# A change to a kernel

A Trainium2 kernel in raw Bass. Each change is traced through the code before it is run; then its result is given, and at the end why.

## The inputs

From the reference program:

~~~python
D_MODEL = 1024
BATCH = 1
SEQ = 256
DEPTH = 2
HEAD_DIM = 64
BRANCH_WIDTH = 512
N_BRANCH = 4
SSM_HEADS = 8
SSM_HEAD_DIM = 64
SSM_INNER = SSM_HEADS * SSM_HEAD_DIM
SSM_GROUPS = 2
SSM_STATE = 128
SSM_CONV = 4
SSM_CHUNK = 256
SSM_CONV_CH = SSM_INNER + 2 * SSM_GROUPS * SSM_STATE
FOX_HEADS = 8
MOBA_HEADS = 8
MOBA_BLOCK = 256
MOBA_TOPK = 3
MOBA_Q_BLOCK = 64
DSA_HEADS = 8
IDX_HEADS = 4
IDX_DIM = 64
DSA_TOPK = 256
Q_BLOCK = 128
ROPE_THETA = 10000.0
FFN_HIDDEN = -(-8 * D_MODEL // (3 * 256)) * 256
EPS = 1e-6
IN_SPLITS = (
    SSM_INNER, SSM_INNER, SSM_GROUPS * SSM_STATE, SSM_GROUPS * SSM_STATE, SSM_HEADS,
    FOX_HEADS * HEAD_DIM, FOX_HEADS * HEAD_DIM, FOX_HEADS * HEAD_DIM, FOX_HEADS,
    MOBA_HEADS * HEAD_DIM, MOBA_HEADS * HEAD_DIM, MOBA_HEADS * HEAD_DIM,
    DSA_HEADS * HEAD_DIM, DSA_HEADS * HEAD_DIM, DSA_HEADS * HEAD_DIM,
    IDX_HEADS * IDX_DIM, IDX_DIM, IDX_HEADS,
)
D_IN = sum(IN_SPLITS)
MEM_LEN = 256
NORM_EPS = 1e-6
def setup_inputs(seed=0):
    out = dict(first_inputs(seed))
    for name, value in second_inputs(seed + 1).items():
        if name != "x":
            out[name + "_2"] = value
    return out
def setup_inputs(seed=0):
    import zlib
    import numpy as np
    out = dict(_drawn_inputs(seed))
    spreads = {}
    factors = {'b_gate': 4.061,
     'mla_norm_q_2': 8.0,
     'mla_norm_kv_2': 5.012,
     'sg_ln_g_2': 3.588,
     'sg_ln_b_2': 8.0,
     'gla_b_gate_2': 5.486,
     'gla_norm_2': 2.746,
     'dn_norm_2': 3.48,
     'norm_xattn_2': 8.0,
     'norm_mem_2': 5.727}
    for name, (base, spread) in spreads.items():
        noise = np.random.default_rng([zlib.crc32(name.encode()), seed]).standard_normal(out[name].shape)
        drawn = base * np.exp(spread * noise) if base else spread * noise
        out[name] = jnp.asarray(drawn.astype(out[name].dtype))
    for name, factor in factors.items():
        out[name] = (out[name] * factor).astype(out[name].dtype)
    return out
~~~

## The kernel

This version passes the check below. Parts that the changes do not touch are left out, as marked.

~~~python
from contextlib import ExitStack
from dataclasses import dataclass
import numpy as np
import concourse.bass as bass
from concourse import mybir
F32 = mybir.dt.float32
F32R = mybir.dt.float32r
BF16 = mybir.dt.bfloat16
I32 = mybir.dt.int32
U32 = mybir.dt.uint32
ALU = mybir.AluOpType
ACT = mybir.ActivationFunctionType
AX_X = mybir.AxisListType.X
P = 128
# ... lines 15 to 22 left out
C_ID, C_U, C_MT, C_MQ, N_CONST = 0, 128, 640, 768, 896
# ... lines 24 to 48 left out
        same = r[:, None] // (2 * b) == r[None, :] // (2 * b)
# ... lines 50 to 93 left out
        self.engine, self.done = engine, done
    def wait_ge(self, sem, n):
        self.engine.wait_ge(sem, n + self.done[sem.name])
# ... lines 97 to 103 left out
GAINED_1 = {
    "wk_ps": 18, "wk_free": 9, "qv_ps": 9,
    "gpost_in": 64, "landed0": 464, "landed1": 496, "landed2": 464, "par_in": 64, "small_in": 64, "sgw_in": 320,
    "w_small": 336, "tr_ps": 8, "full": 42, "half_used": 34, "par_ps": 1, "few_ps": 1, "cum_ps": 1, "cb_ps": 1,
    "xs_ps": 1, "dec_ps": 8, "ix_ps": 1, "y_ps": 1, "qk_ps": 12, "yt_ps": 4, "pt_ps": 6, "o_ps": 6, "pr_ps": 16,
    "out_used": 3, "mix_ps": 2, "dn_ps": 2, "in_ms": 4, "hi_ok": 87, "nhi_ok": 8, "free_a": 42, "spe": 3,
    "silu_ok": 2, "cb_ok": 1, "dec_ok": 8, "ix_rl": 1, "ex_ok": 12, "yt_out": 1, "pt_a": 6, "ot_ok": 6,
    "sig_ok": 2, "yh_ok": 4, "mh_ok": 4, "ssq_ok": 6, "ms_ok": 6, "fg_free": 11, "hh_ok": 11, "xn_ok": 8,
    "nlo_ok": 8, "lo_ok": 87, "pad_ok": 2, "par_ok": 1, "spv": 2, "lcat_ok": 1, "cum_ok": 2, "free_v": 10,
    "rope_ok": 10, "xs_ok": 1, "sc_ok": 2, "msq_ok": 1, "mx_ok": 12, "yt_ok": 1, "pn_ok": 12, "pt_v": 6,
    "isc_ok": 1, "pen_ok": 2, "yl_ok": 4, "pr_free": 16, "mg_ok": 14, "ml_ok": 4, "x_ok": 4, "fu_free": 11,
    "hs_ok": 11, "in_rs": 2, "rstd_ok": 7
}
GAINED_2 = {
    "ix_ps": 14,
# ... lines 119 to 134 stand in the diff
W1 = 512
HID1 = 2816
KH1 = HID1 // P
LEAD = [(0, "z"), (2568, "fv")]
IN1 = [(0, 512, []), (0, 512, []), (2568, 512, []), (2568, 512, [])]
IN1 += [
    (None, P, [("F", 0, 1, "few", 0)]),
# ... lines 142 to 179 left out
def first_block(nc, ctx, sems, n_chain, ps, x, x_in, con, con_in, con_bf, bfc, start, a):
    place = [29056]
    def at(name, shape, dt=F32, offset=None):
        size = int(np.prod(shape[1:])) * (2 if dt == BF16 else 4)
        if offset is None:
            offset = place[0]
            place[0] = (offset + size + 31) // 32 * 32
        return nc.alloc_sbuf_tensor_at("a_" + name, shape, dt, offset=offset)
# ... lines 188 to 191 left out
    ident = con[:, C_ID:C_ID + P]
# ... lines 193 to 201 left out
    base = place[0]
# ... lines 203 to 210 left out
    base = place[0]
# ... lines 212 to 215 left out
    base = place[0]
# ... lines 217 to 220 left out
    base = place[0]
# ... lines 222 to 227 left out
    base = place[0]
# ... lines 229 to 232 left out
    base = place[0]
# ... lines 234 to 268 left out
    ssq_ok, ms_ok, msq_ok, rstd_ok = sem("ssq_ok"), sem("ms_ok"), sem("msq_ok"), sem("rstd_ok")
# ... lines 270 to 274 left out
    dec_ps, dec_ok, sc_ok = sem("dec_ps"), sem("dec_ok"), sem("sc_ok")
# ... lines 276 to 283 left out
    pr_ps, pr_free, mg_ok, mh_ok, ml_ok = (sem(n) for n in ("pr_ps", "pr_free", "mg_ok", "mh_ok", "ml_ok"))
    out_used, mix_ps, half_used = sem("out_used"), sem("mix_ps"), sem("half_used")
    fg_free, fu_free, hh_ok, hs_ok, dn_ps = (sem(n) for n in ("fg_free", "fu_free", "hh_ok", "hs_ok", "dn_ps"))
    sum_a, gate_sum, up_sum = sem("wk_ps"), sem("wk_free"), sem("qv_ps")
# ... lines 288 to 346 left out
    def params(sp_, l):
# ... lines 348 to 350 left out
        row = 0
        for name, n in (("conv_w", 32), ("conv_b", 8), ("ssm_norm", 4), ("b_gate", 32)):
            src = a[name][bass.ds(l, 1)]
            src = src.rearrange("a j (k p) -> (a j k) p", p=P) if name == "conv_w" else \
                src.rearrange("a (k p) -> (a k) p", p=P)
            sp_.dma_start(par[row:row + n, :], src).then_inc(par_in, 16)
            row += n
    def sync(sp_, l, prior, following):
        sp_ = Counting(sp_, earlier(l, 0))
        for h, (k, c, source) in enumerate(parts):
# ... lines 361 to 379 left out
            for r, (name, at_, n, src, issued, _) in enumerate(ROPE):
                if issued == h:
                    t, to = dst[name][:, at_:at_ + n, :], (swap0, swap1)[r % 2][:, 0:n, :]
                    sp_.wait_ge(*freed[unit["in", src, 0]])
                    if r >= 2:
                        sp_.wait_ge(free_v, r - 1)
                    for q in range(4):
                        of = q ^ 1 if n == 2 else (q ^ 1) % 2
                        sp_.dma_start(to[32 * q:32 * q + 32], t[32 * of:32 * of + 32]).then_inc(swap_in[r % 2], 16)
# ... lines 389 to 408 left out
    def params_turn(pe, l, bank):
        Counting(pe, earlier(l, 0)).wait_ge(par_in, 64)
        nc.tensor.transpose(ps[:, bank, 0:NPAR1], par[:, :], ident[0:NPAR1, 0:NPAR1]).then_inc(par_ps, 1)
# ... lines 412 to 448 left out
    def hi_tile(act, l, e, t):
        act = Counting(act, earlier(l, 0))
        for j in range(2):
            act.wait_ge(tr_ps, 4 * e + 2 * t + j + 1)
            nc.scalar.copy(*tile_of(nhi, e, t, j)).then_inc(nhi_ok, 1)
# ... lines 454 to 467 left out
        T = nc.tensor
# ... lines 469 to 859 left out
    def scalar(act, l, prior, following):
# ... lines 861 to 904 left out
        def relus():
            act.wait_ge(ix_ps, 1)
            for t in range(NT):
                w = P * (t + 1)
                for j in range(2):
                    src = ps[:, 4 + 2 * j:6 + 2 * j, t * P:t * P + w]
# ... lines 911 to 1125 left out
    def vector(dve, l, prior, following):
        V = nc.vector
        dve = Counting(dve, earlier(l, 0))
        def link(ins):
            n_chain[0] += 1
            ins.then_inc(dch, 1)
            dve.wait_for(dch, n_chain[0])
# ... lines 1133 to 1272 left out
        def normalise(n, half):
# ... lines 1274 to 1278 left out
            V.tensor_tensor(p_, p_, rinv[:, a:b].unsqueeze(2).broadcast_to([P, 4, w]), ALU.mult).then_inc(pn_ok, 1)
# ... lines 1280 to 1306 left out
        def gated(i):
# ... lines 1308 to 1313 left out
            src = ps[:, 4 + i % 4, :].rearrange("p (b c) -> p b c", b=2)
            gt = gates[:, GATE_SLOT[n] + 2 * m:GATE_SLOT[n] + 2 * m + 2, :]
            out = merged[:, 2 * m:2 * m + 2, :]
            if n == 0:
                V.tensor_tensor(out, src, gt, ALU.mult).then_inc(pr_free, 1)
# ... lines 1319 to 1321 left out
            V.tensor_tensor(rt[:, :, :], src, gt, ALU.mult).then_inc(pr_free, 1)
            dve.wait_ge(pr_free, i + 1)
            V.tensor_tensor(out, out, rt[:, :, :], ALU.add).then_inc(mg_ok, 1)
        def merged_lo(m):
            dve.wait_ge(mh_ok, m + 1)
            V.tensor_tensor(nlo[:, 2 * m:2 * m + 2, :], merged[:, 2 * m:2 * m + 2, :],
                            nhi[:, 2 * m:2 * m + 2, :].bitcast(F32), ALU.subtract).then_inc(ml_ok, 1)
        if prior is None:
            scale_in(dve.engine, l, 0)
            dve.wait_for(first_hi, 1)
            V.tensor_tensor(part(wlo, 0)[:, 0:2, :], part(ring, 0)[:, 0:2, :], part(whi, 0)[:, 0:2, :].bitcast(F32),
                            ALU.subtract).then_inc(first_lo, 1)
            lo_in(dve.engine, l, 0)
            dve.wait_ge(hi_ok, 1)
            V.tensor_tensor(part(wlo, 0)[:, 2:4, :], part(ring, 0)[:, 2:4, :], part(whi, 0)[:, 2:4, :].bitcast(F32),
                            ALU.subtract).then_inc(lo_ok, 1)
# ... lines 1338 to 1431 left out
        for i in range(H_FIN + 2, H_END - 1):
# ... lines 1433 to 1464 left out
            if 0 <= q < KH1 // 2:
                dve.wait_ge(hh_ok, q + 1)
                V.tensor_tensor(hidden_of(hlo, q), hid[:, 2 * q:2 * q + 2, :],
                                hidden_of(hhi, q).bitcast(F32), ALU.subtract).then_inc(hs_ok, 1)
# ... lines 1469 to 1478 left out
    def gpsimd(pool, l, prior, following):
# ... lines 1480 to 1488 left out
        for n, (e, t) in enumerate(((2, 0), (3, 0), (2, 1), (3, 1), (4, 0), (4, 1))):
            pool.wait_ge(ms_ok, n + 1)
# ... lines 1491 to 1523 left out
def second_block(nc, ctx, sems, n_chain, ps, x, con, bfc, a, y):
    place = [29056]
    def at(name, shape, dt=F32, offset=None):
        size = int(np.prod(shape[1:])) * (2 if dt == BF16 else 4)
        if offset is None:
            offset = place[0]
            place[0] = (offset + size + 31) // 32 * 32
        return nc.alloc_sbuf_tensor_at("b_" + name, shape, dt, offset=offset)
# ... lines 1532 to 1535 left out
    def flat(t):
        return t.rearrange("p a b -> p (a b)")
    ident = con[:, C_ID:C_ID + P]
# ... lines 1539 to 1552 left out
    lmask = con2[:, C2_LV:C2_LV + 8 * P].rearrange("p (n i) -> p n i", n=8)
# ... lines 1554 to 1563 left out
    base = top - 12288 - 16384 - 32768
# ... lines 1565 to 1575 left out
    cqk = at("cqk", [P, NT, 384], offset=base + 24576)
    kT = at("kT", [MLA_D, 4, SEQ], offset=base + 28672)
    place[0] = base = top
    big = at("big", [P, 3, KD * SEQ])
    tmp96 = at("tmp96", [MLA_D, 2, SEQ], offset=base)
    keA, keB = at("keA", [P, 4, SEQ], offset=base), at("keB", [P, 4, SEQ], offset=base + 4096)
    l2s, l2r = at("l2s", [P, 4, SEQ], offset=base + 8192), at("l2r", [P, 4, SEQ], offset=base + 12288)
# ... lines 1583 to 1590 stand in the diff
    hhi, hlo = (at(n, [P, SPLITS, 2 * SEQ], F32R, offset=base + i * 6144) for i, n in enumerate(("hhi", "hlo")))
    xm0, gpre = at("xm0", [P, NT, D], offset=base + 12288), at("gpre", [P, D], offset=base + 20480)
    upt = at("upt", [P, 2, 2 * SEQ], offset=base + 12288)
    base = top - 12288 - 16384
    qA = at("qA", [P, 4, P], offset=base)
    xm = probs[:, :, :].rearrange("p (t a) b -> p t (a b)", t=NT)
    base = base + 8192
# ... lines 1598 to 1600 left out
    base = place[0]
# ... lines 1602 to 1621 left out
    ssq_ok, ms_ok, msq_ok, rstd_ok, xn_ok, x_ok = (
        sem(n) for n in ("ssq_ok", "ms_ok", "msq_ok", "rstd_ok", "xn_ok", "x_ok"))
# ... lines 1624 to 1630 left out
    ln_ok, mix_ps, mix_ok = sem("ln_ok"), sem("mix_ps"), sem("mix_ok")
    cum_ps, df_ok, le_ok, lev_ok = sem("cum_ps"), sem("df_ok"), sem("le_ok"), sem("lev_ok")
    s01_ok = sem("s01_ok")
    sa_zero, sa_ps, sa_ok, go_ps, go_ok, sil_ok, hn_ok = (
        sem(n) for n in ("sa_zero", "sa_ps", "sa_ok", "go_ps", "go_ok", "sil_ok", "hn_ok"))
    cum_ok, eg_ok, dec_ps, dec_ok, lt_ok = (sem(n) for n in ("cum_ok", "eg_ok", "dec_ps", "dec_ok", "lt_ok"))
    tk_ps, tk_ok, kk_ps, at_ok = sem("tk_ps"), sem("tk_ok"), sem("kk_ps"), sem("at_ok")
    x0_ps, x0_ok, lm_ok, yy_ps, yy_ok, zz_ps, xx_ok = (
        sem(n) for n in ("x0_ps", "x0_ok", "lm_ok", "yy_ps", "yy_ok", "zz_ps", "xx_ok"))
    u_ps, u_ok, st_ps, st_ok, ks_ps, do_ps = (
        sem(n) for n in ("u_ps", "u_ok", "st_ps", "st_ok", "ks_ps", "do_ps"))
    turn_ps, yh_ok, yl_ok, sig_ok = sem("turn_ps"), sem("yh_ok"), sem("yl_ok"), sem("sig_ok")
    pr_free, mg_ok, mh_ok, ml_ok = sem("pr_free"), sem("mg_ok"), sem("mh_ok"), sem("ml_ok")
    out_used, res_ps, r2_ok = sem("out_used"), sem("res_ps"), sem("r2_ok")
    wk_ps, wk_free, qv_ps, qv_free = sem("wk_ps"), sem("wk_free"), sem("qv_ps"), sem("qv_free")
    xs_ps, xpn_ok, xpt_ok, oh_ok, ol_ok = (
        sem(n) for n in ("xs_ps", "xpn_ok", "xpt_ok", "oh_ok", "ol_ok"))
# ... lines 1648 to 1653 left out
    def cols(src, l, c, n):
        return src[bass.ds(l, 1), :, c:c + n].rearrange("a (k p) c -> p (a k) c", p=P)
    def rows(src, l, r, k, c=None):
        src = src[bass.ds(l, 1), r:r + k * P, :] if c is None else src[bass.ds(l, 1), r:r + k * P, 0:c]
# ... lines 1658 to 1697 left out
    row_pair = [ps[:, 4 + 2 * i:6 + 2 * i, :].rearrange("p b (s i) -> p (b s) i", s=4) for i in range(2)]
# ... lines 1699 to 1718 left out
    def params(sp_, l):
# ... lines 1720 to 1725 left out
        row = 0
        for name, n in (("norm_xattn_2", 8), ("norm_mem_2", 8), ("norm_mlp_2", 8),
                        ("mla_norm_q_2", 2), ("mla_norm_kv_2", 1), ("sg_b_2", 4), ("dn_conv_2", 24)):
            src = a[name][bass.ds(l, 1)]
            if name == "dn_conv_2":
                src = src.rearrange("a j (k p) -> (a j k) p", p=P)
            elif name == "sg_b_2":
                src = src.rearrange("a g p -> (a g) p")
            else:
                src = src.rearrange("a (k p) -> (a k) p", p=P)
            sp_.dma_start(par[row:row + n, :], src).then_inc(par_in, 16)
# ... lines 1737 to 1740 left out
        V = nc.vector
        def link(ins):
            n_chain[0] += 1
            ins.then_inc(dch, 1)
            dve.wait_ge(dch, n_chain[0])
# ... lines 1746 to 1765 left out
    def sync(sp_, l, prior, following):
# ... lines 1767 to 1787 left out
        for h, (_, _, source) in enumerate(parts):
# ... lines 1789 to 1806 left out
            if h == 10:
                sp_.wait_ge(mq_ok, 1)
                for to, src in ((64, 80), (80, 64)):
                    sp_.dma_start(probs[to:to + 16, 0:5, :], qT[src:src + 16, :, :]).then_inc(rope_in, 16)
            if h == 21:
                sp_.wait_ge(kk_ps, 1)
                sp_.dma_start(xm[:, :, :], a["mem_2"].rearrange("a (t p) d -> p (a t) d", p=P)
                              ).then_inc(mem_in, 16)
        if following is None:
            to = y.rearrange("a (t p) d -> p (a t) d", p=P)
            for t, part_, n in ((0, slice(0, D), 1), (1, slice(0, 512), 3), (1, slice(512, D), 4)):
                sp_.wait_for(y_ok, n)
                sp_.dma_start(to[:, t, part_], x[:, t, part_]).then_inc(y_done, 16)
            sp_.wait_for(y_done, 64)
    def params_turn(pe, l, bank):
        Counting(pe, earlier(DEPTH, l)).wait_ge(par_in, 112)
        nc.tensor.transpose(ps[:, bank, 0:NPAR2], par[:, :], ident[0:NPAR2, 0:NPAR2]).then_inc(par_ps, 1)
# ... lines 1824 to 1854 left out
    def hi_in(act, l, t):
        act = Counting(act, earlier(DEPTH, l))
        for j in range(2):
            act.wait_ge(tr_ps, 2 * t + j + 1)
            nc.scalar.copy(*halves_in(nhi, t, j)).then_inc(nhi_ok, 1)
# ... lines 1860 to 1866 left out
    def tensor(pe, l, prior, following):
        T = nc.tensor
# ... lines 1869 to 1956 left out
        def residual_rows(h, i, t):
# ... lines 1958 to 1965 left out
            if i == 3:
                mm.then_inc(res_ps, 1)
            elif t == 1:
                mm.then_inc(out_used, 1)
# ... lines 1970 to 2047 left out
        def spatial_mix():
# ... lines 2049 to 2054 left out
            mm.then_inc(mix_ps, 1)
        def gla_level(j):
# ... lines 2057 to 2064 left out
            for t in range(NT if j else 1):
                for h in range(4):
                    r = slice(32 * h, 32 * h + 32)
# ... lines 2068 to 2075 left out
            mm.then_inc(sa_ps, 1)
        def gla_out():
# ... lines 2078 to 2085 left out
            mm.then_inc(go_ps, 1)
        def b_turn(n):
            b = bank(("turn", n)) if n < 3 else ps[:, 3, :]
            pe.wait_ge(*((o_ok, 1), (mix_ok, 2), (hn_ok, 1), (hn_ok, 2))[n])
            src = uv if n == 1 else ob
            for i in range(2):
                for t in range(NT):
                    mm = T.transpose(b[:, i * SEQ + t * P:i * SEQ + (t + 1) * P],
                                     src[:, t, i * P:(i + 1) * P], ident)
            mm.then_inc(turn_ps, 1)
        def decay_rows():
            pe.wait_ge(sa_ok, 9)
            pe.wait_ge(beta_ok, 1)
            for t in range(NT):
                for h in range(4):
                    s = system(t, h)
                    out = row_pair[0][:, s, :]
                    T.matmul(out, column(lcat[:, t, P + h:P + h + 1], P), upper, start=True, stop=False)
                    T.matmul(out, ident_bf, maskT_bf, start=False, stop=True)
                    mm = T.matmul(row_pair[1][:, s, :], column(beta[:, t, h:h + 1], P), ident,
                                  start=True, stop=True)
            mm.then_inc(dec_ps, 1)
        def kv_turn():
            pe.wait_ge(l2_ok, 1)
            pe.wait_ge(go_ok, 1)
            pe.wait_ge(mix_ok, 1)
            for t in range(NT):
                for b in range(2):
                    T.transpose(ps[:, 2, t * W2 + b * P:t * W2 + (b + 1) * P],
                                dnc[:, 4 + b, t * P:(t + 1) * P], ident)
            for b in range(2):
                mm = T.transpose(ps[:, 3, b * P:(b + 1) * P], dnc[:, 2 + b, 0:P], ident)
            mm.then_inc(tk_ps, 1)
        def key_products():
            pe.wait_ge(l2_ok, 1)
            pe.wait_ge(dec_ok, 1)
            pe.wait_ge(lt_ok, 1)
            for t in range(NT):
                for hb in range(2):
                    for i, blk in enumerate((2 + hb, hb)):
                        for j in range(2):
                            r = slice(64 * j, 64 * j + 64)
# ... lines 2128 to 2174 stand in the diff
            mm.then_inc(u_ps, 1)
        def state():
            pe.wait_ge(u_ok, 1)
            for h in range(4):
                r = slice(64 * (h % 2), 64 * (h % 2) + 64)
                mm = T.matmul(ps[r, 3, (h // 2) * 64:(h // 2 + 1) * 64], kd[:, h * 64:(h + 1) * 64],
                              u[:, 0, h * 64:(h + 1) * 64], start=True, stop=True)
            mm.then_inc(st_ps, 1)
        def state_products():
            pe.wait_ge(st_ok, 1)
            for h in range(4):
                r, hb = slice(64 * (h % 2), 64 * (h % 2) + 64), h // 2
# ... lines 2187 to 2189 left out
            mm.then_inc(ks_ps, 1)
        def delta_out():
# ... lines 2192 to 2196 left out
            mm.then_inc(do_ps, 1)
# ... lines 2198 to 2262 left out
        def cross_qk(h):
            pe.wait_ge(qv_free, h + 1)
            pe.wait_ge(wk_free, 4)
# ... lines 2266 to 2277 left out
        def cross_pv(h):
            pe.wait_ge(xpt_ok, h + 1)
            pe.wait_ge(qv_free, 4 + h + 1)
# ... lines 2281 to 2305 left out
        for i in range(4):
# ... lines 2307 to 2309 left out
            if i == 0:
                pe.wait_ge(pr_free, 16)
            residual_rows(H_OUT2 + i, i, 1)
        for i in range(4):
            h = H_WK + i
            pe.wait_ge(lo_ok, h + 1)
            pe.wait_ge(*((nlo_ok, 8) if i < 2 else (wk_free, i - 1)))
# ... lines 2317 to 2322 left out
        for i in range(8):
            h = H_WQ + i
            pe.wait_ge(lo_ok, h + 1)
            if i >= 2:
                pe.wait_ge(qv_free, i - 1)
# ... lines 2328 to 2334 left out
        for i in range(2):
# ... lines 2336 to 2338 left out
            if i == 0:
                pe.wait_ge(qv_free, 8)
# ... lines 2341 to 2355 left out
        def up_turn(i):
# ... lines 2357 to 2361 left out
            mm.then_inc(turn_ps, 1)
# ... lines 2363 to 2384 left out
        def down_rows(i, t):
# ... lines 2386 to 2398 left out
            if i == 15:
                mm.then_inc(res_ps, 1)
# ... lines 2401 to 2410 left out
    def split_hi(act, l, h, prior):
# ... lines 2412 to 2417 left out
        nc.scalar.copy(part(whi, h), part(ring, h)).then_inc(hi_ok, 1)
    def scalar(act, l, prior, following):
        A = nc.scalar
# ... lines 2421 to 2426 left out
        def squares(e, t, src):
            A.activation(dump[:, t, :], src, ACT.Square, accum_out=ssq[:, e, t:t + 1]).then_inc(ssq_ok, 1)
            n_ssq[0] += 1
            act.wait_ge(ssq_ok, n_ssq[0])
            A.activation(msq[:, e, t:t + 1], ssq[:, e, t:t + 1], ACT.Identity, bias=eps[:, 0:1], scale=1.0 / D
                         ).then_inc(ms_ok, 1)
# ... lines 2433 to 2447 left out
        def evict_cq():
            for t in range(NT):
# ... lines 2450 to 2454 left out
                A.copy(cqk[:, t, :], ps[:, 2 + t, 0:384]).then_inc(cq_out, 1)
        def evict(h, gate_func=ACT.Copy):
            act.wait_ge(full, filled["in", h])
            b = ps[:, unit["in", h] % 2, :]
            if h == FEW2:
                A.copy(qT[64:96, 4, :], b[64:96, 0:SEQ])
                ins = A.copy(fewS[:, :], b[:, 0:SEQ])
            elif h in GATE_AT:
# ... lines 2463 to 2465 left out
            else:
                _, kind, name, at_ = IN2[h]
                to = dst[name]
                if name == "gqk":
                    A.activation(to[:, 0, :], b[:, 0:SEQ], ACT.Copy, scale=32 ** -0.5)
                    ins = A.copy(to[:, 1, :], b[:, SEQ:2 * SEQ])
                elif kind == "F":
                    ins = A.copy(to[:, at_:at_ + 2, :], b.rearrange("p (a b) -> p a b", a=2))
                else:
                    func = ACT.Gelu_apprx_tanh if name == "uv" else ACT.Copy
                    ins = A.activation(to[:, :, at_:at_ + 256], b.rearrange("p (t c) -> p t c", t=NT), func)
# ... lines 2477 to 2484 left out
        def turn_hi(n):
            act.wait_ge(turn_ps, n + 1)
            if n >= 2:
                act.wait_ge(full, filled["br", n - 2, 3])
            b = ps[:, unit["turn", n] % 2, :] if n < 3 else ps[:, 3, :]
            A.copy(ybuf[n % 2][0][:, :, :], b.rearrange("p (a b) -> p a b", a=2)).then_inc(yh_ok, 1)
        def level_exps(g, ke_):
            act.wait_ge(df_ok, g + 1)
            A.activation(ke_[:, :, :], ke_[:, :, :], ACT.Abs).then_inc(le_ok, 1)
# ... lines 2494 to 2513 stand in the diff
        def wk_out(i):
            act.wait_ge(wk_ps, i + 1)
            A.copy(xk[:, 2 * i:2 * i + 2, :], ps[:, 6 + i % 2, :].rearrange("p (a b) -> p a b", a=2)
                   ).then_inc(wk_free, 1)
        def qv_out(i):
            act.wait_ge(qv_ps, i + 1)
# ... lines 2520 to 2523 left out
            else:
                h = i - 4
                ins = A.copy(xv[:, :, h * 256:(h + 1) * 256], b.rearrange("p (t c) -> p t c", t=NT))
            ins.then_inc(qv_free, 1)
# ... lines 2528 to 2533 left out
        def cross_p(h):
            act.wait_ge(pt_ps, 1 + h + 1)
            A.copy(pT[:, 2 * h:2 * h + 2, :], ps[:, 4 + h, :].rearrange("p (a b) -> p a b", a=2)
                   ).then_inc(xpt_ok, 1)
        def cross_hi(h):
            act.wait_ge(o_ps, 1 + h + 1)
            A.copy(nhi[:, 2 * h:2 * h + 2, :], ps[:, 4 + h, :].rearrange("p (a b) -> p a b", a=2)
                   ).then_inc(oh_ok, 1)
        act.wait_ge(par_ok, 1)
        for i in range(1, H_OUT2):
            if i == 2:
                evict_cq()
            if i >= 3 and i - 1 not in BRANCH_AT:
                if i - 1 == 12:
                    act.wait_ge(o_ps, 1)
                if i - 1 == 16:
                    act.wait_ge(turn_ps, 2)
                if i - 1 == 21:
                    act.wait_ge(pr_free, 4)
                if i - 1 == 26:
                    act.wait_ge(pr_free, 8)
# ... lines 2555 to 2564 left out
            if i == 6:
                act.wait_ge(up_q, 1)
                A.activation(qT[:, 0:4, :], L[0:MLA_D, 0:4, :], ACT.Copy, scale=MLA_D ** -0.5)
                A.copy(kT[0:64, :, :], L[0:64, 4:8, :])
                A.copy(mv[:, :, :], ps[:, 2, :].rearrange("p (t c) -> p t c", t=NT)).then_inc(mq_ok, 1)
# ... lines 2570 to 2591 left out
            if i == 11:
                act.wait_ge(pt_ps, 1)
                A.copy(pT[:, 0:4, 0:P], L[:, 0:4, 0:P]).then_inc(pt_a, 1)
# ... lines 2595 to 2604 left out
            if i == 17:
                act.wait_ge(dec_ps, 1)
# ... lines 2607 to 2629 left out
            if i == 31:
                act.wait_ge(pr_free, 12)
# ... lines 2632 to 2658 left out
        for i in range(H_UP + 1, H_END2 - 2):
            if i <= H_DN2:
# ... lines 2661 to 2664 left out
                else:
                    b = 2 * (j % 2)
                    A.copy(hid[:, 2 * j:2 * j + 2, :], ps[:, b:b + 2, 0:SEQ]).then_inc(sum_a, 1)
            hi(i + 2)
            if i == H_UP + 2:
                for j in range(2):
                    act.wait_ge(turn_ps, 5 + j)
# ... lines 2672 to 2677 left out
            if 0 <= q < 16:
# ... lines 2679 to 2681 left out
                A.copy(hidden_of(hhi, q), hid[:, 2 * q:2 * q + 2, :]).then_inc(hh_ok, 1)
# ... lines 2683 to 2705 left out
    def vector(dve, l, prior, following):
        V = nc.vector
        dve = Counting(dve, earlier(DEPTH, l))
        def link(ins):
            n_chain[0] += 1
            ins.then_inc(dch, 1)
            dve.wait_for(dch, n_chain[0])
# ... lines 2713 to 2815 left out
        def cumulated():
# ... lines 2817 to 2821 left out
            V.tensor_tensor(egam[:, 2, :], gam[:, 2, :], gam[:, 0, :], ALU.subtract).then_inc(cum_ok, 1)
# ... lines 2823 to 2855 left out
        def attention_out():
# ... lines 2857 to 2859 left out
            V.tensor_tensor(heads(ob[:, :, :]), ps[:, 2, :].rearrange("p (s c) -> p s c", c=64),
                            rinv[:, :].unsqueeze(2).broadcast_to([P, 8, 64]), ALU.mult).then_inc(o_ok, 1)
        def spatial_gate():
            dve.wait_ge(mix_ps, 1)
# ... lines 2864 to 2870 left out
        def scores(j):
            dve.wait_ge(sa_ps, 4 if j < 4 else 7 if j < 7 else 9)
# ... lines 2873 to 2880 left out
            eye = lmask[:, 7, :].bitcast(U32).unsqueeze(1).broadcast_to([P, 4, P])
            for t in range(NT):
                if j == 4:
                    ins = V.copy_predicated(SaT[:, :, t, :], eye, ps[:, 4:8, c + t * P:c + (t + 1) * P])
                else:
                    w = level(j)[2]
                    mask = second_half(lmask[:, (j if j < 4 else j - 1) - 1, :].bitcast(U32), w)
                    ins = V.copy_predicated(second_half(SaT[:, :, t, :], w),
                                            mask.unsqueeze(1).broadcast_to([P, 4, 64 // w, w]),
# ... lines 2890 to 2897 left out
        def turn_lo(n):
# ... lines 2899 to 2901 left out
            ins = V.tensor_tensor(lo_[:, :, :], b.rearrange("p (a b) -> p a b", a=2),
                                  hi_[:, :, :].bitcast(F32), ALU.subtract)
# ... lines 2904 to 2908 left out
        def head_norm_2(e, gate_):
            dve.wait_ge(rstd_ok, POWER[e, 0])
            link(V.tensor_tensor(heads(ob[:, :, :]), heads(ob[:, :, :]),
                                 rstd[:, e, :].unsqueeze(2).broadcast_to([P, 8, 64]), ALU.mult))
            V.tensor_tensor(ob[:, :, :], ob[:, :, :], gate_[:, :, :], ALU.mult).then_inc(hn_ok, 1)
# ... lines 2914 to 2917 left out
        def gla_result():
            dve.wait_ge(go_ps, 1)
            dve.wait_ge(turn_ps, 1)
            V.tensor_copy(ob[:, :, :], ps[:, 2, :].rearrange("p (t c) -> p t c", t=NT)).then_inc(go_ok, 1)
            dve.wait_ge(go_ok, 1)
        def lower_rows():
            dve.wait_ge(dec_ok, 1)
            V.tensor_tensor(LT[:, :, :], decT[:, :, :], row_pair[1], ALU.mult).then_inc(lt_ok, 1)
        def right_sides():
            dve.wait_ge(tk_ps, 1)
            dve.wait_ge(eg_ok, 1)
            V.tensor_tensor(heads(rv), ps[:, 2, :].rearrange("p (s c) -> p s c", c=64),
                            beta[:, :, :].rearrange("p t h -> p (t h)").unsqueeze(2)
                            .broadcast_to([P, 8, 64]), ALU.mult)
            V.tensor_tensor(kd[:, :].rearrange("p (h c) -> p h c", c=64),
                            ps[:, 3, 0:W2].rearrange("p (h c) -> p h c", c=64),
                            egam[:, 2, :].unsqueeze(2).broadcast_to([P, 4, 64]), ALU.mult).then_inc(tk_ok, 1)
# ... lines 2935 to 2969 stand in the diff
            return v.rearrange("p (b a) -> p b a", b=2).unsqueeze(3).broadcast_to([P, 2, 2, 64])
        kS, qS = (ps[:, 4:6, i * P:(i + 1) * P].rearrange("p a (b c) -> p b a c", b=2) for i in range(2))
        def first_state():
            dve.wait_ge(u_ps, 1)
            V.tensor_copy(u[:, 0, :], ps[:, 2, 0:W2]).then_inc(u_ok, 1)
        def state_out():
            dve.wait_ge(st_ps, 1)
            V.tensor_copy(ssb[:, :], ps[:, 3, 0:P]).then_inc(st_ok, 1)
            link(V.tensor_tensor(rinv[:, 0:4], beta[:, 1, :], egam[:, 1, :], ALU.mult))
        def second_rhs():
            dve.wait_ge(ks_ps, 1)
            link(V.tensor_tensor(by_head(tq[:, 0, :]), kS, per_head(rinv[:, 0:4]), ALU.mult))
            V.tensor_tensor(rv[:, 1, :], rv[:, 1, :], tq[:, 0, :], ALU.subtract).then_inc(st_ok, 1)
            link(V.tensor_tensor(by_head(tq[:, 1, :]), qS, per_head(egam[:, 1, :]), ALU.mult))
        def second_state():
            dve.wait_ge(u_ps, 2)
            V.tensor_copy(u[:, 1, :], ps[:, 2, W2:2 * W2]).then_inc(u_ok, 1)
        def delta_result():
            dve.wait_ge(do_ps, 1)
            dve.wait_ge(turn_ps, 3)
            V.tensor_copy(ob[:, 0, :], ps[:, 3, 0:W2])
            link(V.tensor_tensor(ob[:, 1, :], ps[:, 3, W2:2 * W2], tq[:, 1, :], ALU.add))
        def gated(n, m):
# ... lines 2993 to 3000 left out
            if n == 0:
                V.tensor_tensor(out, b, gt, ALU.mult).then_inc(pr_free, 1)
# ... lines 3003 to 3005 left out
            V.tensor_tensor(lnp[:, :, :], b, gt, ALU.mult).then_inc(pr_free, 1)
            dve.wait_ge(pr_free, i + 1)
            V.tensor_tensor(out, out, lnp[:, :, :], ALU.add).then_inc(mg_ok, 1)
        def merged_lo(m):
            dve.wait_ge(mh_ok, m + 1)
            V.tensor_tensor(nlo[:, 2 * m:2 * m + 2, :], merged[:, 2 * m:2 * m + 2, :],
                            nhi[:, 2 * m:2 * m + 2, :].bitcast(F32), ALU.subtract).then_inc(ml_ok, 1)
        def residual(r, t):
            b = OUT_BANK[t] if r < 2 else 4 + 2 * t
            dve.wait_ge(res_ps, 2 * r + t + 1)
# ... lines 3016 to 3020 left out
            if following is None and t == 1:
                for half, done in ((slice(0, 512), y_ok), (slice(512, D), x_ok)):
# ... lines 3023 to 3037 left out
        def cross_lo(h):
            dve.wait_ge(oh_ok, h + 1)
            V.tensor_tensor(nlo[:, 2 * h:2 * h + 2, :], ps[:, 4 + h, :].rearrange("p (a b) -> p a b", a=2),
                            nhi[:, 2 * h:2 * h + 2, :].bitcast(F32), ALU.subtract).then_inc(ol_ok, 1)
# ... lines 3042 to 3044 left out
        for i in range(2, H_OUT2):
# ... lines 3046 to 3067 left out
            if i == 3:
                mla_scaled()
                dve.wait_ge(sgw_ps, 1)
                V.tensor_tensor(wsT[:, :, :], ps[:, 6, :].rearrange("p (g i) -> p g i", g=4),
                                upper.unsqueeze(1).broadcast_to([P, 4, P]), ALU.mult).then_inc(wsT_ok, 1)
# ... lines 3073 to 3120 left out
                    gated(0, m)
            if i == 21:
                turn_lo(2)
            if 20 <= i <= 25:
                if i == 23:
                    norm_in(2, xm)
                if i == 25:
# ... lines 3128 to 3134 stand in the diff
                state_out()
            if i == 27:
                second_rhs()
            if i == 28:
                delta_result()
                head_norm_1(5)
            if i == 29:
# ... lines 3142 to 3179 left out
        for i in range(H_UP + 1, H_END2 - 1):
            lo(i + 1)
            if i == H_UP + 6:
                dve.wait_ge(ms_ok, 6)
# ... lines 3184 to 3194 left out
            if 0 <= q < 16:
                dve.wait_ge(hh_ok, q + 1)
                V.tensor_tensor(hidden_of(hlo, q), hid[:, 2 * q:2 * q + 2, :],
                                hidden_of(hhi, q).bitcast(F32), ALU.subtract).then_inc(hl_ok, 1)
# ... lines 3199 to 3226 left out
    def gpsimd(pool, l, prior, following):
# ... lines 3228 to 3230 left out
        for n, (e, t, w) in enumerate(POWERS):
# ... lines 3232 to 3234 left out
            if e in (2, 6):
                n_ms[0] += 1
                pool.wait_ge(ms_ok, n_ms[0])
# ... lines 3238 to 3256 left out
def build(nc, a, y):
    with ExitStack() as ctx:
        ps = ctx.enter_context(nc.psum_tensor("ps", [P, 8, 512], F32))
        x = ctx.enter_context(nc.sbuf_tensor("x", [P, NT, D], F32))
        con = ctx.enter_context(nc.sbuf_tensor("con", [P, N_CONST], F32))
# ... lines 3262 to 3326 left out
~~~

## The check

Each version is built for the chip and then run in the instruction-level simulator with its race detector on. The run must end, and the outputs must be finite and agree with the reference within bounds. A version can fail by a data race, a semaphore race, a deadlock, NaN or inf, wrong values, a read of memory that it has not written, or a refusal by the build. The simulator fills memory that was never written with NaN and refuses most reads of bytes that still belong to an earlier tile.

## Change 1, to the kernel above

~~~diff
--- before.py
+++ after.py
@@ -119,16 +119,16 @@
     "gpost_in": 16, "par_in": 112, "landed0": 448, "landed1": 448, "landed2": 480, "sgw_in": 16, "w_small": 48,
     "small_in": 112, "rope_ps": 32, "mem_in": 16, "par_ps": 1, "tr_ps": 16, "cq_ps": 2, "cq_used": 1, "full": 42,
     "sgw_ps": 1, "few_ps": 1, "ct_ps": 1, "up_q": 1, "cum_ps": 1, "l2_ps": 1, "qk_ps": 2, "pt_ps": 5, "o_ps": 5,
-    "mix_ps": 1, "sa_ps": 9, "turn_ps": 6, "go_ps": 1, "dec_ps": 1, "tk_ps": 1, "kk_ps": 1, "x0_ps": 12,
-    "yy_ps": 12, "zz_ps": 12, "u_ps": 2, "st_ps": 1, "ks_ps": 1, "do_ps": 1, "out_used": 6, "res_ps": 6,
+    "mix_ps": 1, "sa_ps": 9, "turn_ps": 6, "go_ps": 1, "dec_ps": 1, "tk_ps": 1, "kk_ps": 1, "x0_ps": 6,
+    "yy_ps": 6, "zz_ps": 6, "u_ps": 2, "st_ps": 1, "ks_ps": 1, "do_ps": 1, "out_used": 6, "res_ps": 6,
     "wk_ps": 4, "qv_ps": 8, "xs_ps": 4, "up_ps": 16, "dn_used": 15, "hi_ok": 84, "in_ms": 4, "nhi_ok": 24,
     "ssq_ok": 8, "cq_out": 2, "free_a": 26, "ct_ok": 1, "spe": 2, "mq_ok": 1, "silu_ok": 3, "l2_sq": 1,
     "l2_rt": 1, "le_ok": 4, "ex_ok": 6, "pt_a": 1, "sil_ok": 2, "yh_ok": 4, "eg_ok": 1, "dec_ok": 1, "sig_ok": 2,
-    "x0_ok": 12, "yy_ok": 12, "ms_ok": 6, "mh_ok": 4, "wk_free": 4, "qv_free": 8, "xpt_ok": 4, "oh_ok": 4,
+    "x0_ok": 6, "yy_ok": 6, "ms_ok": 6, "mh_ok": 4, "wk_free": 4, "qv_free": 8, "xpt_ok": 4, "oh_ok": 4,
     "up_free": 16, "hh_ok": 16, "par_ok": 1, "lo_ok": 84, "xn_ok": 12, "nlo_ok": 16, "pad_ok": 2, "msq_ok": 4,
     "cn_ok": 1, "wsT_ok": 1, "spv": 2, "beta_ok": 1, "lcat_ok": 1, "rope_ok": 1, "cum_ok": 1, "df_ok": 2,
     "ln_ok": 1, "mx_ok": 6, "pt_v": 1, "lev_ok": 2, "o_ok": 1, "mix_ok": 2, "sa_ok": 9, "free_v": 3, "l2_ok": 1,
-    "go_ok": 1, "hn_ok": 2, "tk_ok": 1, "lt_ok": 1, "xx_ok": 14, "at_ok": 1, "lm_ok": 12, "pr_free": 16,
+    "go_ok": 1, "hn_ok": 2, "tk_ok": 1, "lt_ok": 1, "xx_ok": 7, "at_ok": 1, "lm_ok": 5, "pr_free": 16,
     "mg_ok": 12, "u_ok": 2, "st_ok": 2, "yl_ok": 1, "ml_ok": 4, "x_ok": 6, "xpn_ok": 4, "ol_ok": 4, "hs_ok": 14,
     "r2_ok": 1, "hl_ok": 16, "in_rs": 2, "rstd_ok": 8, "sa_zero": 1
 }
@@ -1583,8 +1583,14 @@
     SaT = at("SaT", [P, 4, NT, P], offset=base + 8192)
     S01, gqk = at("S01", [P, 4, P], offset=base + 16384), at("gqk", [P, 2, SEQ], offset=base + 18432)
     gv, gog = at("gv", [P, NT, W2], offset=base + 20480), at("gog", [P, NT, W2], offset=base + 22528)
-    decT, LT, LTm, X, XT, Y = (at(n, [P, 8, P], offset=base + 4096 * i)
-                               for i, n in enumerate(("decT", "LT", "LTm", "X", "XT", "Y")))
+    decT, LT, XT = (at(n, [P, 8, P], offset=base + 4096 * i) for i, n in ((0, "decT"), (1, "LT"), (4, "XT")))
+    LTm, XTd, X, LTd, Y = (at(n, [P, 8, 64], offset=base + 2048 * i)
+                           for i, n in ((4, "LTm"), (5, "XTd"), (6, "X"), (7, "LTd"), (10, "Y")))
+    DIAG = [(slice(64 * q, 64 * q + 64), slice(64 * q, 64 * q + 64)) for q in range(2)]
+    LOW, HIGH = slice(0, 64), slice(64, P)
+    BLOCKS = [(2 * p + s, q) for p in range(4) for s, q in ((0, 0), (1, 1), (1, 0), (0, 1))]
+    def turned_at(lv, s, q):
+        return (DIAG[s % 2][0], 2 * (s // 2) + q) if lv > 1 else (DIAG[q][0], s)
     attnT = decT
     xk, xq = at("xk", [P, KD, SEQ], offset=base), at("xq", [P, KD, SEQ], offset=base + 8192)
     xv = at("xv", [P, NT, D], offset=base + 16384)
@@ -2128,47 +2134,54 @@
                             mm = T.matmul(row_pair[i][:, system(t, 2 * hb + j), :], dnc[r, 2 + hb, t * P:(t + 1) * P],
                                           dnc[r, blk, t * P:(t + 1) * P], start=True, stop=True)
             mm.then_inc(kk_ps, 1)
+        def of(bank_, n):
+            return ps[:, bank_, n * 64:(n + 1) * 64]
         def first_inverse():
             pe.wait_ge(tk_ok, 1)
-            for p in range(2):
-                pe.wait_ge(xx_ok, p + 1)
-                for s in range(4 * p, 4 * p + 4):
-                    mm = T.transpose(ps[:, 2 + p, (s % 4) * P:(s % 4 + 1) * P], XT[:, s, :], ident)
-                mm.then_inc(x0_ps, 1)
+            pe.wait_ge(xx_ok, 1)
+            for s in range(8):
+                for r, c in DIAG:
+                    mm = T.matmul(of(2, s)[r], XTd[r, s, :], ident[r, c], start=True, stop=True)
+            mm.then_inc(x0_ps, 1)
         def solve_y(lv):
-            for p in range(2):
-                it = 2 * (lv - 1) + p
-                pe.wait_ge(lm_ok, it + 1)
-                pe.wait_ge(xx_ok, it + 1)
-                if lv == 1:
-                    pe.wait_ge(x0_ok, p + 1)
-                for s in range(4 * p, 4 * p + 4):
-                    mm = T.matmul(ps[:, 2 + p, (s % 4) * P:(s % 4 + 1) * P], LTm[:, s, :], X[:, s, :],
-                                  start=True, stop=True)
-                mm.then_inc(yy_ps, 1)
+            pe.wait_ge(xx_ok, lv)
+            if lv == 1:
+                pe.wait_ge(x0_ok, 1)
+            if lv < 6:
+                pe.wait_ge(lm_ok, lv)
+                for s, q in BLOCKS:
+                    r, (to, n) = DIAG[q][0], turned_at(lv, s, q)
+                    mm = T.matmul(of(2, n)[to], LTm[r, s, :], X[r, s, :], start=True, stop=True)
+            else:
+                for s in range(8):
+                    mm = T.matmul(of(2, s)[HIGH], LT[LOW, s, HIGH], X[LOW, s, :], start=True, stop=True)
+            mm.then_inc(yy_ps, 1)
         def solve_z(lv):
-            for p in range(2):
-                it = 2 * (lv - 1) + p
-                pe.wait_ge(yy_ok, it + 1)
-                if it == 1:
-                    pe.wait_ge(at_ok, 1)
-                if lv > 1:
-                    pe.wait_ge(x0_ok, it + 1)
-                for s in range(4 * p, 4 * p + 4):
-                    c = slice((s % 4) * P, (s % 4 + 1) * P)
-                    if lv < 6:
-                        mm = T.matmul(ps[:, 4 + 2 * p, c], XT[:, s, :], Y[:, s, :], start=True, stop=True)
-                    else:
-                        mm = T.matmul(ps[:, 5 + 2 * p, c], Y[:, s, :], XT[:, s, :], start=True, stop=True)
-                mm.then_inc(zz_ps, 1)
+            pe.wait_ge(yy_ok, lv)
+            if lv == 1:
+                pe.wait_ge(at_ok, 1)
+            else:
+                pe.wait_ge(x0_ok, lv)
+            if lv < 6:
+                for s, q in BLOCKS:
+                    r, n = turned_at(lv, s, q)
+                    mm = T.matmul(of(4, s)[DIAG[q][0]], XTd[r, n, :], Y[r, n, :], start=True, stop=True)
+            else:
+                for s in range(8):
+                    mm = T.matmul(of(4, s)[LOW], Y[HIGH, s, :], XT[HIGH, s, HIGH], start=True, stop=True)
+            mm.then_inc(zz_ps, 1)
         def inverse_turn(lv):
-            for p in range(2):
-                pe.wait_ge(xx_ok, 2 * (lv - 1) + p + 1)
-                for s in range(4 * p, 4 * p + 4):
-                    mm = T.transpose(ps[:, 5 + 2 * p, (s % 4) * P:(s % 4 + 1) * P], X[:, s, :], ident)
-                mm.then_inc(x0_ps, 1)
+            pe.wait_ge(xx_ok, lv)
+            if lv < 6:
+                for p in range(4):
+                    mm = T.transpose(ps[:, 5, p * P:(p + 1) * P], flat(X[:, 2 * p:2 * p + 2, :]), ident)
+            else:
+                for s in range(8):
+                    for r, c in DIAG:
+                        mm = T.matmul(of(5, s)[r], X[r, s, :], ident[r, c], start=True, stop=True)
+            mm.then_inc(x0_ps, 1)
         def solution(t):
-            pe.wait_ge(*((xx_ok, 14), (st_ok, 2))[t])
+            pe.wait_ge(*((xx_ok, 7), (st_ok, 2))[t])
             for h in range(4):
                 mm = T.matmul(ps[:, 2, t * W2 + h * 64:t * W2 + (h + 1) * 64], XT[:, system(t, h), :],
                               rv[:, t, h * 64:(h + 1) * 64], start=True, stop=True)
@@ -2494,20 +2507,22 @@
             act.wait_ge(le_ok, 2 * g + 1)
             A.activation(ke_[:, :, :], ke_[:, :, :], ACT.Exp, scale=-1.0).then_inc(le_ok, 1)
         def inverse_out():
-            for p in range(2):
-                act.wait_ge(x0_ps, p + 1)
-                A.copy(flat(X[:, 4 * p:4 * p + 4, :]), ps[:, 2 + p, :]).then_inc(x0_ok, 1)
+            act.wait_ge(x0_ps, 1)
+            A.copy(flat(X), ps[:, 2, :]).then_inc(x0_ok, 1)
         def inverse_turned(lv):
-            for p in range(2):
-                act.wait_ge(x0_ps, 2 * (lv - 1) + p + 1)
-                A.copy(flat(XT[:, 4 * p:4 * p + 4, :]), ps[:, 5 + 2 * p, :]).then_inc(x0_ok, 1)
+            act.wait_ge(x0_ps, lv)
+            if lv < 6:
+                A.copy(flat(XTd), ps[:, 5, :]).then_inc(x0_ok, 1)
+                return
+            for r, c in DIAG:
+                ins = A.copy(XT[r, :, c], ps[r, 5, :].rearrange("p (s i) -> p s i", s=8))
+            ins.then_inc(x0_ok, 1)
         def y_out(lv):
-            for p in range(2):
-                it = 2 * (lv - 1) + p
-                act.wait_ge(yy_ps, it + 1)
-                if it >= 2:
-                    act.wait_ge(zz_ps, it - 1)
-                A.copy(flat(Y[:, 4 * p:4 * p + 4, :]), ps[:, 2 + p, :]).then_inc(yy_ok, 1)
+            act.wait_ge(yy_ps, lv)
+            if lv >= 2:
+                act.wait_ge(zz_ps, lv - 1)
+            r = slice(0, P) if lv < 6 else HIGH
+            A.copy(flat(Y[r]), ps[r, 2, :]).then_inc(yy_ok, 1)
         def merged_hi(m):
             act.wait_ge(mg_ok, m + 9)
             A.copy(nhi[:, 2 * m:2 * m + 2, :], merged[:, 2 * m:2 * m + 2, :]).then_inc(mh_ok, 1)
@@ -2935,35 +2950,35 @@
         def lower():
             dve.wait_ge(kk_ps, 1)
             dve.wait_ge(lt_ok, 1)
-            link(V.tensor_tensor(LT[:, :, :], LT[:, :, :], row_pair[0], ALU.mult))
-            eye = ident.unsqueeze(1).broadcast_to([P, 4, P])
-            for p in range(2):
-                s = slice(4 * p, 4 * p + 4)
-                link(V.tensor_tensor(XT[:, s, :], LT[:, s, :], lmask[:, 6:7, :].broadcast_to([P, 4, P]), ALU.mult))
-                V.tensor_tensor(XT[:, s, :], eye, XT[:, s, :], ALU.subtract).then_inc(xx_ok, 1)
+            V.memset(XT[HIGH, :, LOW], 0.0)
+            for r, c in DIAG:
+                V.tensor_tensor(LTd[r, :, :], LT[r, :, c], row_pair[0][r, :, c], ALU.mult)
+            link(V.tensor_tensor(LT[LOW, :, HIGH], LT[LOW, :, HIGH], row_pair[0][LOW, :, HIGH], ALU.mult))
+            for r, c in DIAG:
+                ins = V.tensor_tensor(XTd[r, :, :], LTd[r, :, :], lmask[r, 6:7, c].broadcast_to([64, 8, 64]), ALU.mult)
+            link(ins)
+            for r, c in DIAG:
+                ins = V.tensor_tensor(XTd[r, :, :], ident[r, c].unsqueeze(1).broadcast_to([64, 8, 64]), XTd[r, :, :],
+                                      ALU.subtract)
+            ins.then_inc(xx_ok, 1)
         def intra():
             V.tensor_tensor(attnT[:, :, :], decT[:, :, :], row_pair[1], ALU.mult).then_inc(at_ok, 1)
         def level_mask(lv):
-            for p in range(2):
-                it = 2 * (lv - 1) + p
-                s = slice(4 * p, 4 * p + 4)
-                if it >= 2:
-                    dve.wait_ge(yy_ps, it - 1)
-                V.tensor_tensor(LTm[:, s, :], LT[:, s, :], lmask[:, 6 - lv:7 - lv, :].broadcast_to([P, 4, P]),
-                                ALU.mult).then_inc(lm_ok, 1)
+            if lv >= 2:
+                dve.wait_ge(yy_ps, lv - 1)
+            for r, c in DIAG:
+                ins = V.tensor_tensor(LTm[r, :, :], LTd[r, :, :], lmask[r, 6 - lv:7 - lv, c].broadcast_to([64, 8, 64]),
+                                      ALU.mult)
+            ins.then_inc(lm_ok, 1)
         def inverse(lv):
-            for p in range(2):
-                it = 2 * (lv - 1) + p
-                s = slice(4 * p, 4 * p + 4)
-                dve.wait_ge(zz_ps, it + 1)
-                dve.wait_ge(xx_ok, it + 1)
-                if lv < 6:
-                    ins = V.tensor_tensor(X[:, s, :], X[:, s, :],
-                                          ps[:, 4 + 2 * p, :].rearrange("p (s i) -> p s i", s=4), ALU.subtract)
-                else:
-                    ins = V.tensor_tensor(XT[:, s, :], XT[:, s, :],
-                                          ps[:, 5 + 2 * p, :].rearrange("p (s i) -> p s i", s=4), ALU.subtract)
-                ins.then_inc(xx_ok, 1)
+            dve.wait_ge(zz_ps, lv)
+            dve.wait_ge(xx_ok, lv)
+            z = ps[:, 4, :].rearrange("p (s i) -> p s i", s=8)
+            if lv < 6:
+                ins = V.tensor_tensor(X[:, :, :], X[:, :, :], z, ALU.subtract)
+            else:
+                ins = V.tensor_scalar(XT[LOW, :, HIGH], z[LOW], -1.0, None, ALU.mult)
+            ins.then_inc(xx_ok, 1)
         def by_head(v):
             return v.rearrange("p (b a c) -> p b a c", b=2, a=2)
         def per_head(v):
@@ -3128,7 +3143,7 @@
                     for m in range(4):
                         gated(1, m)
                 inverse(i - 19)
-                if i < 25:
+                if i < 24:
                     level_mask(i - 18)
             if i == 26:
                 first_state()
~~~

### Trace

1. Hunks in order.
   - GAINED_2: x0_ps, yy_ps, zz_ps, x0_ok, yy_ok go from 12 to 6; xx_ok 14 to 7; lm_ok 12 to 5.
   - Layout: decT, LT and XT keep [P,8,128]. LTm, X and Y become [P,8,64], and XTd and LTd are added at that shape. DIAG, LOW, HIGH, BLOCKS and turned_at are new.
   - Tensor engine: first_inverse, solve_y, solve_z, inverse_turn work on 64x64 blocks in banks 2, 4, 5; solution waits xx_ok 7.
   - Scalar engine: inverse_out, inverse_turned, y_out.
   - Vector engine: lower, level_mask, inverse.
   - Call site: level_mask is called for `i < 24` instead of `i < 25`.

2. Layout bytes from base. decT is 0-4096 and LT 4096-8192. The small buffers hold 8*64*4 = 2048 bytes: LTm 8192-10240, XTd 10240-12288, X 12288-14336, LTd 14336-16384. XT is 16384-20480 and Y 20480-22528. Nothing overlaps inside the set, and the span stays within the old 24576.

3. Do earlier tenants of those bytes still have readers? lower() now writes XTd (inside SaT, 8192-12288) and LTd (inside l2r, 12288-16384). For l2r: lower waits kk_ps 1, and key_products waits l2_ok 1, so the normalisation is over. For SaT: the last reader is gla_out, and gla_result on the vector queue waits go_ps 1. The old level_mask(1) wrote LTm there from the same queue. The call sites of gla_result, lower and level_mask(1) are left out, so their spacing cannot be read. Later, xq covers LTd; its eviction follows tensor work issued after solution, which waits xx_ok 7, an increment behind every LTd read.

4. Counts. x0_ps: first_inverse 1, then inverse_turn for lv 2 to 6, total 6; x0_ok likewise. yy and zz: one per level, 6. xx_ok: lower 1 plus inverse 1 to 6, total 7. lm_ok: level_mask(1), then `level_mask(i - 18)` for i = 20..23, levels 2 to 5, total 5; solve_y asks `lm_ok, lv` only for lv < 6. All agree with the table.

5. lower() operands. LTd[r] = LT[r,:,c] * row_pair[0][r,:,c]: one SBUF and one PSUM input. LT[LOW,:,HIGH] is multiplied in place and linked, so LTd is read only after a wait on a later instruction of the same FIFO queue. XTd = LTd * mask 6, link, then ident[r,c] - XTd. Both SBUF inputs start at partition 0 or both at 64, so the Trainium skill's VectorE rule on start quadrants holds. The memset fills XT[HIGH,:,LOW].

6. Is XT complete for solution, which reads all 128x128? HIGH/LOW: memset. Diagonals: inverse_turned(6), both halves. LOW/HIGH: inverse(6), `tensor_scalar(XT[LOW, :, HIGH], z[LOW], -1.0, ...)`. The scalar-engine part is seen by the tensor engine through x0_ok 6 in solve_z(6), the vector part through xx_ok 7. No unwritten byte remains.

7. Level 1 by hand. first_inverse: lhsT XTd[r,s,:], rhs ident[r,c], giving X = XTd transposed at bank 2 column block s, half q. inverse_out copies all 512 columns. solve_y(1): turned_at gives (DIAG[q], s), so Y[q half, s] = Lm X. solve_z(1): XTd[q half, s] transposed times Y, out of(4,s)[q half]; inverse subtracts from X[q half, s]. The masks for lv 1 to 5 (block sizes 2 to 32) lie inside the 64x64 diagonal blocks.

8. Level 3, with s = 5, q = 0. inverse_turn transposes X[:,4:6,:] into bank 5 columns 256-383. Element X[64q+i, s, j] lands at partition 64*(s%2)+j, column 256+64q+i, so block n = 4+q. turned_at gives (HIGH, 4), which matches. solve_y writes of(2,4)[HIGH] from rows LOW of LTm and X. solve_z uses XTd[HIGH,4] and Y[HIGH,4] and writes of(4,5)[LOW], the q = 0 half. The 16 blocks fill all of banks 2 and 4, so y_out reads nothing stale.

9. Level 6. Y = L21 X11: lhsT LT[LOW,s,HIGH], rhs X[LOW], out at HIGH; y_out copies HIGH only. z = Y^T X22^T at LOW: lhsT Y[HIGH], rhs XT[HIGH,s,HIGH]. Its negative is the transpose of -X22 L21 X11, exactly XT's upper block. Operands share partitions in every matmul.

10. Write-after-read. Bank 2: solve_y(1) waits x0_ok 1; later levels follow yy_ok lv-1 in solve_z. Bank 4: solve_y(lv) waits xx_ok lv, after inverse(lv-1) read it; at lv 1 row_pair[0] was read before xx_ok 1. Bank 5: x0_ok lv-1 was waited in solve_z(lv-1). LTm: level_mask(lv) waits yy_ps lv-1. Y: y_out waits zz_ps lv-1. XTd: x0_ps lv follows xx_ok lv, hence zz_ps lv-1. X: inverse(lv) waits zz_ps lv, issued after inverse_turn(lv) and solve_y(lv) on a queue whose matmuls complete in order. X's first writer is ordered through x0_ok 1.

11. Row tiles. For lv 2 to 5, solve_y issues rows 64 to columns 64 (s=1,q=1), then rows 0 to columns 64 (s=1,q=0), both into bank 2 HIGH. The skill's PSUM page states that writes from different row tiles into one bank and quadrant at the same time raise a collision on silicon. No wait separates them, so the hazard is real for the chip. Does the check see it? All are one engine's writes, to disjoint columns, in issue order. In key_products `r = slice(64 * j, 64 * j + 64)` also alternates row tiles, but system() is left out, so its banks are unknown; kS does keep h%2 in separate banks. The printed lines do not settle it; an instruction-level run that takes TensorE in queue order would not object.

12. Other legality. `flat(X)` and `flat(XTd)` rearrange a whole buffer rather than a slice; the described rearrange on a tensor supports it. Identity matmuls in fp32 change values by rounding at most.

13. Weighing. Algebra, counts, coverage and reuse all close. The riskiest new access is the turned XTd/Y block placement at lv 2 to 5, closed by turned_at matching the pairwise transpose into bank 5. The open point is the shared bank between row tiles, which could surface as a PSUM conflict. The forecast is that the version passes.

Verdict before the run: it passes the check (chance of passing: 71 in 100).

### Result

The version failed with a data race.

~~~text
PsumBankConflict: PSUM bank conflict (core 0): PE WRITE(ps) and the earlier PE WRITE(ps) both use PSUM bank 2, partitions 64-95, and nothing orders them: the earlier instruction is PE instruction #8820 and engine PE is only synchronized with PE instructions through #8794. PSUM collision: two Tensor Engine matmuls from different row tiles (stationary operands at SBUF partitions 64 and 0, tiling mode 64x64) write the same PSUM bank quadrant (partitions 64-127 and 64-127) without ordering. The PE array runs different row tiles of one tiling mode concurrently; on trn2 this is NRT error 1004 (PSUM_COLLISION) at 4 or more fp32 columns per matmul and silently wrong sums at 1-2 columns.
Prior Instruction I-10533 :  PE Matmult out=[dt.float32@ps_set+263232:[[4096, 64], [1, 64]]] in=[dt.float32@b_X_168_set+32832:[[512, 64], [1, 64]], dt.float32@b_LTm_166_set+32832:[[512, 64], [1, 64]]] start_tensor_calc=True stop_tensor_calc=True tile_size=(64, 64) tile_position=(64, 64) 
Current Instruction I-10534 :  PE Matmult out=[dt.float32@ps_set+263168:[[4096, 64], [1, 64]]] in=[dt.float32@b_X_168_set+64:[[512, 64], [1, 64]], dt.float32@b_LTm_166_set+64:[[512, 64], [1, 64]]] start_tensor_calc=True stop_tensor_calc=True tile_size=(64, 64) tile_position=(0, 64) 
~~~

## Trying a fix

Step 11 found it: instructions I-10533 and I-10534 are its `solve_y` matmuls for s = 1, rows 64 then 0, both into bank 2, partitions 64-127. The same slip stands in `solve_z`, bank 4. A repair must give each row tile its own bank.

~~~diff
--- before.py
+++ after.py
@@ -2137,4 +2137,6 @@
         def of(bank_, n):
             return ps[:, bank_, n * 64:(n + 1) * 64]
+        def apart(bank_, n):
+            return of(bank_ + n % 2, n // 2)
         def first_inverse():
             pe.wait_ge(tk_ok, 1)
@@ -2152,8 +2154,8 @@
                 for s, q in BLOCKS:
                     r, (to, n) = DIAG[q][0], turned_at(lv, s, q)
-                    mm = T.matmul(of(2, n)[to], LTm[r, s, :], X[r, s, :], start=True, stop=True)
+                    mm = T.matmul(apart(2, n)[to], LTm[r, s, :], X[r, s, :], start=True, stop=True)
             else:
                 for s in range(8):
-                    mm = T.matmul(of(2, s)[HIGH], LT[LOW, s, HIGH], X[LOW, s, :], start=True, stop=True)
+                    mm = T.matmul(apart(2, s)[HIGH], LT[LOW, s, HIGH], X[LOW, s, :], start=True, stop=True)
             mm.then_inc(yy_ps, 1)
         def solve_z(lv):
@@ -2166,8 +2168,8 @@
                 for s, q in BLOCKS:
                     r, n = turned_at(lv, s, q)
-                    mm = T.matmul(of(4, s)[DIAG[q][0]], XTd[r, n, :], Y[r, n, :], start=True, stop=True)
+                    mm = T.matmul(apart(4, s)[DIAG[q][0]], XTd[r, n, :], Y[r, n, :], start=True, stop=True)
             else:
                 for s in range(8):
-                    mm = T.matmul(of(4, s)[LOW], Y[HIGH, s, :], XT[HIGH, s, HIGH], start=True, stop=True)
+                    mm = T.matmul(apart(4, s)[LOW], Y[HIGH, s, :], XT[HIGH, s, HIGH], start=True, stop=True)
             mm.then_inc(zz_ps, 1)
         def inverse_turn(lv):
@@ -2523,5 +2525,6 @@
                 act.wait_ge(zz_ps, lv - 1)
             r = slice(0, P) if lv < 6 else HIGH
-            A.copy(flat(Y[r]), ps[r, 2, :]).then_inc(yy_ok, 1)
+            A.copy(Y[r, :, :].rearrange("p (k b) i -> p k b i", b=2),
+                   ps[r, 2:4, 0:256].rearrange("p b (k i) -> p k b i", k=4)).then_inc(yy_ok, 1)
         def merged_hi(m):
             act.wait_ge(mg_ok, m + 9)
@@ -2974,9 +2977,12 @@
             dve.wait_ge(zz_ps, lv)
             dve.wait_ge(xx_ok, lv)
-            z = ps[:, 4, :].rearrange("p (s i) -> p s i", s=8)
+            r = slice(0, P) if lv < 6 else LOW
+            z = ps[r, 4:6, 0:256].rearrange("p b (k i) -> p k b i", k=4)
             if lv < 6:
-                ins = V.tensor_tensor(X[:, :, :], X[:, :, :], z, ALU.subtract)
+                to = X[:, :, :].rearrange("p (k b) i -> p k b i", b=2)
+                ins = V.tensor_tensor(to, to, z, ALU.subtract)
             else:
-                ins = V.tensor_scalar(XT[LOW, :, HIGH], z[LOW], -1.0, None, ALU.mult)
+                to = XT[LOW, :, HIGH].rearrange("p (k b) i -> p k b i", b=2)
+                ins = V.tensor_scalar(to, z, -1.0, None, ALU.mult)
             ins.then_inc(xx_ok, 1)
         def by_head(v):
~~~

From level 2 on, `n % 2` equals q in `solve_y` and `s % 2` picks the rows in `solve_z`, so every bank sees one row tile per output half. Bank 3 is free after `tk_ok`; bank 5 has been read by the time `x0_ok` reaches lv. No count changes. The new risk is the four-dimensional views on the scalar and vector engines, or a later fault so far hidden; both look small. Chance of passing: 85 in 100.

The patched version passed the check.

The run confirms that separate banks clear the conflict under the check; a chip did not run the patched version. The patch cures the fault, with no added wait and nothing of the change given up. "A repair must give each row tile its own bank" is too strong: a semaphore wait between the writes would also order them. "From level 2 on" holds through level 5; at level 6 `solve_y` and `solve_z` each use one row tile. That nothing else uses bank 3 during the solve rests partly on left-out lines, though the kernel before the change also wrote it in `solve_y`. The `solve_z` edits were not tested alone.

## Why change 1 failed

The rule stands in the Trainium skill's PSUM page: different row tiles may not write one bank and quadrant unless software orders them. The replaced code used all 128 rows, as in `LTm[:, s, :]`, so it had no row tiles there. The skill's measurement gives error 1004 at four or more columns, and these matmuls have 64, so a chip would be harmed too (this kernel was not run there).

The trace in hindsight. Step 11 found the exact pair, then let it go with "an instruction-level run that takes TensorE in queue order would not object". That was assumed. The stated check runs with a race detector and fails a version for a data race, and the page that the step cited leaves it to software to synchronise different row tiles on one bank. Disjoint columns do not help, since the rule goes by bank and quadrant.

The step also leaned on `key_products`, whose banks depend on a function left out; that could neither excuse nor convict the new lines.

The step stopped at `solve_y`. In the failing version `solve_z` breaks the same rule at levels 2 to 5: (0,0) reads rows 0-63 and (1,0) reads rows 64-127, and both write `of(4, s)[LOW]`. In the patched version odd `s` goes to bank 5, which `x0_ok` shows to be already read at those levels. Step 13 then ranked a rule break that no wait prevents as an open point. Step 10's reason for bank 5 fails at level 2, since `solve_z(1)` does not wait for `x0_ok`. Nothing breaks there: the earlier read of bank 5, by `lower`, is ordered through `xx_ok` 1. Steps 4 and 8, on the counts and the block placement, hold.

To carry over. When full-height matmuls are split into row tiles, list for each matmul its operand start partition and its output bank and quadrants. Two different row tiles of one tiling mode with no wait or explicit drain between them must not share a bank and quadrant, whatever the columns.
